# A change to a kernel

A Trainium2 kernel in Tile. Each change is traced through the code before it is run; then its result is given, and at the end why.

## The reference

~~~python
import jax, jax.numpy as jnp
from jax import lax
import numpy as np
D_MODEL = 1024
BATCH = 1
SEQ = 256
DEPTH = 1
DEC_BATCH = 1
DEC_SEQ = 1024
PAST_LEN = 128
N_META = 16
GRID_W = 64
HEAD_DIM = 64
ATTN_WIDTH = D_MODEL // 2
N_Q_HEADS = ATTN_WIDTH // HEAD_DIM
N_KV_HEADS = N_Q_HEADS // 4
Q_PER_KV = N_Q_HEADS // N_KV_HEADS
KV_WIDTH = N_KV_HEADS * HEAD_DIM
FOURIER_WIDTH = D_MODEL // 2
N_FOURIER_GROUPS = 4
FOURIER_GROUP = FOURIER_WIDTH // N_FOURIER_GROUPS
D_FF = -(-(8 * D_MODEL) // (3 * 256)) * 256
IN_WIDTH = ATTN_WIDTH + 2 * KV_WIDTH + FOURIER_WIDTH + 2 * D_MODEL
ROPE_AXIS_DIM = HEAD_DIM // 2
ROPE_THETA = 10000.0
Q_BLOCK = 128
EPS = 1e-6
kernel_name = "hybrid_fnet_gqa_axial_rope_encoder"
def rms_norm(x, g):
    xf = x.astype(jnp.float32)
    y = xf * lax.rsqrt(jnp.mean(xf * xf, axis=-1, keepdims=True) + EPS) * g.astype(jnp.float32)
    return y.astype(x.dtype)
def grid_positions(n_tokens):
    rows = n_tokens // GRID_W
    meta_row = jnp.full((N_META,), -1.0, jnp.float32)
    meta_col = jnp.arange(N_META, dtype=jnp.float32)
    tok_row = jnp.repeat(jnp.arange(rows, dtype=jnp.float32), GRID_W)
    tok_col = jnp.tile(jnp.arange(GRID_W, dtype=jnp.float32), rows)
    return jnp.concatenate([meta_row, tok_row]), jnp.concatenate([meta_col, tok_col])
def rope_1d(x, ang):
    half = ROPE_AXIS_DIM // 2
    x1, x2 = x[..., :half], x[..., half:]
    c = jnp.cos(ang)[None, :, None, :]
    s = jnp.sin(ang)[None, :, None, :]
    return jnp.concatenate([x1 * c - x2 * s, x2 * c + x1 * s], axis=-1)
def axial_rope(x, row, col):
    inv_freq = 1.0 / (ROPE_THETA ** (jnp.arange(0, ROPE_AXIS_DIM, 2, dtype=jnp.float32) / ROPE_AXIS_DIM))
    ang_r = row[:, None] * inv_freq[None, :]
    ang_c = col[:, None] * inv_freq[None, :]
    xf = x.astype(jnp.float32)
    out = jnp.concatenate([rope_1d(xf[..., :ROPE_AXIS_DIM], ang_r),
                           rope_1d(xf[..., ROPE_AXIS_DIM:], ang_c)], axis=-1)
    return out.astype(x.dtype)
def head_rms_norm(x, g):
    xf = x.astype(jnp.float32)
    y = xf * lax.rsqrt(jnp.mean(xf * xf, axis=-1, keepdims=True) + EPS) * g.astype(jnp.float32)
    return y.astype(x.dtype)
def attention_block(qb, k, v):
    scale = HEAD_DIM ** -0.5
    s = jnp.einsum('bqhgd,bshd->bhgqs', qb, k).astype(jnp.float32) * scale
    p = jax.nn.softmax(s, axis=-1).astype(v.dtype)
    return jnp.einsum('bhgqs,bshd->bqhgd', p, v)
def bidirectional_gqa(q, k, v):
    b = q.shape[0]
    out_meta = attention_block(q[:, :N_META], k, v)
    q_real = q[:, N_META:]
    n = q_real.shape[1]
    nb = n // Q_BLOCK
    q_blocks = q_real.reshape(b, nb, Q_BLOCK, N_KV_HEADS, Q_PER_KV, HEAD_DIM).swapaxes(0, 1)
    out_blocks = lax.map(lambda qb: attention_block(qb, k, v), q_blocks)
    out_real = out_blocks.swapaxes(0, 1).reshape(b, n, N_KV_HEADS, Q_PER_KV, HEAD_DIM)
    out = jnp.concatenate([out_meta, out_real], axis=1)
    return out.reshape(b, out.shape[1], ATTN_WIDTH)
def fourier_mix(f):
    b, l, _ = f.shape
    fg = f.astype(jnp.float32).reshape(b, l, N_FOURIER_GROUPS, FOURIER_GROUP)
    y = jnp.real(jnp.fft.fftn(fg, axes=(1, 3), norm='ortho'))
    return y.reshape(b, l, FOURIER_WIDTH).astype(f.dtype)
def encoder_layer(x, row, col, norm_mix_g, w_in, q_norm_g, k_norm_g, w_attn_o, w_four_o, w_out,
                  norm_ffn_g, w_ffn_in, w_ffn_out):
    b, l, _ = x.shape
    h = rms_norm(x, norm_mix_g)
    z = h @ w_in
    o0 = ATTN_WIDTH
    o1 = o0 + KV_WIDTH
    o2 = o1 + KV_WIDTH
    o3 = o2 + FOURIER_WIDTH
    o4 = o3 + D_MODEL
    q = z[..., :o0].reshape(b, l, N_Q_HEADS, HEAD_DIM)
    k = z[..., o0:o1].reshape(b, l, N_KV_HEADS, HEAD_DIM)
    v = z[..., o1:o2].reshape(b, l, N_KV_HEADS, HEAD_DIM)
    f = z[..., o2:o3]
    g_attn = jax.nn.sigmoid(z[..., o3:o4])
    g_four = jax.nn.sigmoid(z[..., o4:])
    q = axial_rope(head_rms_norm(q, q_norm_g), row, col)
    k = axial_rope(head_rms_norm(k, k_norm_g), row, col)
    q = q.reshape(b, l, N_KV_HEADS, Q_PER_KV, HEAD_DIM)
    a = bidirectional_gqa(q, k, v) @ w_attn_o
    fo = fourier_mix(f) @ w_four_o
    merged = g_attn * a + g_four * fo
    x = x + merged @ w_out
    h2 = rms_norm(x, norm_ffn_g)
    u = h2 @ w_ffn_in
    gate, up = u[..., :D_FF], u[..., D_FF:]
    x = x + (jax.nn.silu(gate) * up) @ w_ffn_out
    return x
def encode(x, meta_tokens, norm_mix_g, w_in, q_norm_g, k_norm_g, w_attn_o, w_four_o, w_out,
           norm_ffn_g, w_ffn_in, w_ffn_out, final_norm_g):
    b, n, d = x.shape
    row, col = grid_positions(n)
    meta = jnp.broadcast_to(meta_tokens.astype(x.dtype)[None], (b, N_META, d))
    h = jnp.concatenate([meta, x], axis=1)
    for layer in range(DEPTH):
        h = encoder_layer(h, row, col, norm_mix_g[layer], w_in[layer], q_norm_g[layer], k_norm_g[layer],
                          w_attn_o[layer], w_four_o[layer], w_out[layer], norm_ffn_g[layer],
                          w_ffn_in[layer], w_ffn_out[layer])
    h = rms_norm(h, final_norm_g)
    return h[:, N_META:]
def setup_inputs(seed: int = 0) -> dict:
    key = jax.random.key(seed)
    ks = jax.random.split(key, 14)
    def w(k, shape, fan_in, extra=1.0):
        return jax.random.normal(k, shape, jnp.float32) * (fan_in ** -0.5) * extra
    def gain(k, shape):
        return 1.0 + 0.02 * jax.random.normal(k, shape, jnp.float32)
    return {
        "x_prompt": jax.random.normal(ks[0], (BATCH, SEQ, D_MODEL), jnp.float32),
        "x_sample": jax.random.normal(ks[1], (DEC_BATCH, DEC_SEQ, D_MODEL), jnp.float32),
        "meta_tokens": jax.random.normal(ks[2], (N_META, D_MODEL), jnp.float32),
        "norm_mix_g": gain(ks[3], (DEPTH, D_MODEL)),
        "w_in": w(ks[4], (DEPTH, D_MODEL, IN_WIDTH), D_MODEL),
        "q_norm_g": gain(ks[5], (DEPTH, HEAD_DIM)),
        "k_norm_g": gain(ks[6], (DEPTH, HEAD_DIM)),
        "w_attn_o": w(ks[7], (DEPTH, ATTN_WIDTH, D_MODEL), ATTN_WIDTH),
        "w_four_o": w(ks[8], (DEPTH, FOURIER_WIDTH, D_MODEL), FOURIER_WIDTH),
        "w_out": w(ks[9], (DEPTH, D_MODEL, D_MODEL), D_MODEL),
        "norm_ffn_g": gain(ks[10], (DEPTH, D_MODEL)),
        "w_ffn_in": w(ks[11], (DEPTH, D_MODEL, 2 * D_FF), D_MODEL),
        "w_ffn_out": w(ks[12], (DEPTH, D_FF, D_MODEL), D_FF),
        "final_norm_g": gain(ks[13], (D_MODEL,)),
    }
def reference(x_prompt, x_sample, meta_tokens, norm_mix_g, w_in, q_norm_g, k_norm_g, w_attn_o, w_four_o,
              w_out, norm_ffn_g, w_ffn_in, w_ffn_out, final_norm_g):
    y_prompt = encode(x_prompt, meta_tokens, norm_mix_g, w_in, q_norm_g, k_norm_g, w_attn_o, w_four_o,
                      w_out, norm_ffn_g, w_ffn_in, w_ffn_out, final_norm_g)
    y_sample = encode(x_sample, meta_tokens, norm_mix_g, w_in, q_norm_g, k_norm_g, w_attn_o, w_four_o,
                      w_out, norm_ffn_g, w_ffn_in, w_ffn_out, final_norm_g)
    return (y_prompt, y_sample)
_drawn_inputs = setup_inputs
def setup_inputs(seed=0):
    import zlib
    import numpy as np
    out = dict(_drawn_inputs(seed))
    spreads = {}
    factors = {'norm_mix_g': 6.827,
     'q_norm_g': 8.0,
     'k_norm_g': 8.0,
     'norm_ffn_g': 4.168,
     'final_norm_g': 2.739}
    for name, (base, spread) in spreads.items():
        noise = np.random.default_rng([zlib.crc32(name.encode()), seed]).standard_normal(out[name].shape)
        drawn = base * np.exp(spread * noise) if base else spread * noise
        out[name] = __import__('jax').numpy.asarray(drawn.astype(out[name].dtype))
    for name, factor in factors.items():
        out[name] = (out[name] * factor).astype(out[name].dtype)
    return out
~~~

## The kernel

This version passes the check below. Parts that the changes do not touch are left out, as marked.

~~~python
from collections import deque
import numpy as np
import concourse.bacc as bacc
import concourse.bass as bass
import concourse.tile as tile
from concourse import mybir
F32 = mybir.dt.float32
F32R = mybir.dt.float32r
AF = mybir.ActivationFunctionType
ALU = mybir.AluOpType
AX = mybir.AxisListType
PSUM = bass.MemoryType.PSUM
DRAM = bass.MemoryType.DRAM
P = 128
D = 1024
KD = D // P
N_META = 16
# ... lines 18 to 20 left out
NKV = 2
# ... lines 22 to 24 left out
SEQ_S = 1024
SEQ_P = 256
LS = SEQ_S + N_META
LP = SEQ_P + N_META
SCALE = HD ** -0.5
CH_N = (512, 512, 256)
# ... lines 31 to 50 left out
NLS, NLP = 520, 136
NL = NLS + NLP
HL = NL // 2
N_SLOTS = 27
N_TRIPLES = 7
class Slots:
# ... lines 57 to 64 left out
    def get(self, name, dtype=F32, where=""):
        best = []
        if self.free:
            best.append((self.free[0][0] + (1 << 30) * (where == "t"), 2, None))
        if where != "s":
            for i, (dt, _, parts) in self.open.items():
                if dt == dtype and parts:
                    best.append((parts[0][0], 0, i))
            if self.free3:
                best.append((self.free3[0][0] + (1 << 29), 1, None))
        _, kind, i = min(best, key=lambda b: b[:2])
        if kind == 2:
            i = self.free.popleft()[1]
            return Slot(("s", i), self.tile(f"slot{i}", 1, dtype, name))
        if kind == 1:
            when, i = self.free3.popleft()
            self.open[i] = dtype, self.tile(f"three{i}", 3, dtype, name), deque((when, j) for j in range(3))
        _, t, parts = self.open[i]
        j = parts.popleft()[1]
        return Slot(("p", i, j), t[:, j * SLOT : (j + 1) * SLOT])
# ... lines 85 to 87 left out
    def put(self, *slots):
        for s in slots:
            self.clock += 1
            kind, i = s.i[:2]
            if kind == "s":
                self.free.append((self.clock, i))
            elif kind == "t":
                self.free3.append((self.clock, i))
            else:
                parts = self.open[i][2]
                parts.append((self.clock, s.i[2]))
                if len(parts) == 3:
                    del self.open[i]
                    self.free3.append((self.clock, i))
# ... lines 102 to 106 left out
    def v(self, a, b, lo=0):
# ... lines 108 to 111 left out
    for _ in gen:
# ... lines 113 to 123 left out
class Filler:
    def __init__(self, gen):
        self.gen, self.debt, self.live, self.held = gen, 0.0, True, False
    def __call__(self, cost, later=None):
        self.debt += cost
        if self.held and later:
            return
        self.held = False
        while self.live and self.debt > 0:
            try:
                cost = next(self.gen)
                if cost is None:
                    self.held = True
                    return
                self.debt -= cost
            except StopIteration:
                self.live = False
    def rest(self):
        if self.live:
            run_all(self.gen)
def chain(*gens):
    for g in gens:
        yield from g
class Kernel:
    def __init__(self, tc, nc, a, o, pools):
# ... lines 149 to 151 left out
        self.sl = Slots(big, N_SLOTS, N_TRIPLES)
# ... lines 153 to 158 left out
        self.gates = [
            [self.dram.tile([P, n], F32, name=f"gate{u}_{i}") for i, n in enumerate(CH_N)]
            for u in range(16)
        ]
# ... lines 163 to 166 left out
        self.f_d = self.dram.tile([516, NL], F32, name="f_d")
        self.fo_d = [self.dram.tile([P, 1280], F32, name=f"fo_d{i}") for i in range(8)]
    def split(self, src, n, name, lo_engine=None, where=""):
        nc = self.nc
        hi, lo = self.sl.get(name + "h", F32R, where), self.sl.get(name + "l", F32R, where)
# ... lines 172 to 174 left out
    def load_split(self, srcs, n, name, lo_engine=None, where=""):
        raw = self.sl.get(name, F32, where)
        self.nc.sync.dma_start(raw[:, :n], srcs)
        hi, lo = self.split(raw, n, name, lo_engine, where)
        self.sl.put(raw)
        return hi, lo
    def three(self, out, pairs, first=True, last=True):
        mm = self.nc.tensor.matmul
        n = len(pairs)
        for i, ((sh, slo), (mh, ml)) in enumerate(pairs):
            mm(out, sh, mh, start=first and i == 0, stop=False)
            mm(out, sh, ml, start=False, stop=False)
            mm(out, slo, mh, start=False, stop=last and i == n - 1)
# ... lines 188 to 238 left out
    def gained(self, t, ks, lo, hi, pt):
        n = hi - lo
        for part in range(2):
            for j, k in enumerate(ks):
# ... lines 243 to 246 left out
                else:
                    self.nc.vector.scalar_tensor_tensor(l, src, g, f32(h), op0=ALU.mult, op1=ALU.subtract)
    def stage_a(self, ps):
        nc, a, sl = self.nc, self.a, self.sl
        order = [(0, 0), (0, 256), (2, 0), (1, 0), (1, 256)]
        loaded = {}
        def load(i):
            if i >= len(order):
                return
            c, off = order[i]
            src = a["x_prompt"] if c == 2 else a["x_sample"]
            base = off if c == 2 else c * 512 + off
            xs = []
            for j in range(2):
                x = sl.get("x")
                nc.sync.dma_start(x[:, :D], src[base + j * P : base + (j + 1) * P, :])
                xs.append(x)
            loaded[i] = xs
        wf = []
        def load_w():
            if len(wf) < 4:
                wf.append(self.load_split(a["w_f"][len(wf)], D, "wf", nc.vector))
# ... lines 269 to 272 left out
        def tiles(i):
            c, off = order[i]
# ... lines 275 to 277 left out
            for x in loaded.pop(i):
# ... lines 279 to 281 left out
                hs.append(h)
            run_all(self.transpose_pair(hs, self.hT[c], off, ps, f"x{i}"))
            sl.put(*hs)
        def meta():
            self.norm(xm, hm, None, N_META, "m")
            pt = ps.tile([P, 512], F32, tag="tr", name="mtr")
            for k in range(KD):
                nc.tensor.transpose(
                    pt[:, k * N_META : (k + 1) * N_META], hm[:N_META, k * P : (k + 1) * P], self.ident[:N_META, :N_META]
# ... lines 291 to 293 left out
        def fgemm(c, lo, hi):
            n = hi - lo
            for g in range(4):
                wh, wl = wf[g]
                pf = ps.tile([P, 512], F32, tag="mm", name=f"f{c}_{g}")
                self.three(
# ... lines 300 to 305 left out
                if c < 2:
                    b = N_META + 512 * c + lo
                    nc.scalar.copy(self.fT[g][:, b : b + n], pf[:, :n])
                else:
                    b = (g % 2) * 272
                    fp = self.fTp[g // 2]
                    nc.scalar.copy(fp[:, b + N_META : b + 272], pf[:, :256])
                    nc.vector.tensor_copy(fp[:, b : b + N_META], pf[:, 256:272])
                    nc.vector.tensor_copy(self.fT[g][:, :N_META], pf[:, 256:272])
        load(0)
        raw = sl.get("wf")
        nc.sync.dma_start(raw[:, :D], a["w_f"][0])
# ... lines 318 to 321 left out
        with self.tc.manual_schedule(engines={E.PE, E.Activation, E.DVE, E.Pool}):
            x0, x1 = loaded.pop(0)
            h0, h1 = sl.get("h"), sl.get("h")
            ss = self.small.tile([P, 2], F32, tag="ss2", name="ss2")
            nc.scalar.activation(h0[:, :D], x0[:, :D], AF.Square, accum_out=ss[:, 0:1])
            nc.vector.scalar_tensor_tensor(
                h1[:, :D], x1[:, :D], 1.0, x1[:, :D], op0=ALU.mult, op1=ALU.mult, accum_out=ss[:, 1:2]
# ... lines 329 to 332 left out
            for x, h, i in ((x0, h0, 0), (x1, h1, 1)):
                r = self.rstd(ss[:, i : i + 1], 1, 1.0 / D, EPS, f"x0{i}")
                nc.vector.tensor_scalar(h[:, :D], x[:, :D], r[:, 0:1], None, op0=ALU.mult)
            wf.append(self.split(raw, D, "wf"))
            sl.put(raw, x0, x1, rows)
# ... lines 338 to 341 left out
        load(1)
# ... lines 343 to 345 left out
        load(2)
        xm, hm = sl.get("xm"), sl.get("hm")
        nc.sync.dma_start(xm[:N_META, :D], a["meta_tokens"])
        fgemm(0, 0, 256)
        tiles(2)
        meta()
        load(3)
        fgemm(0, 256, 512)
        tiles(3)
        load(4)
        fgemm(2, 0, 272)
        tiles(4)
        fgemm(1, 0, 512)
# ... lines 359 to 371 stand in the diff
            if half == 0:
                units[i] = sl.get("wgh", F32R), sl.get("wgl", F32R)
            hi, lo = units[i]
            s = slice(half * 512, (half + 1) * 512)
            nc.scalar.copy(hi[:, s], raws[i][:, s])
            lo_engine.tensor_tensor(lo[:, s], raws[i][:, s], f32(hi[:, s]), op=ALU.subtract)
            if half:
# ... lines 379 to 385 stand in the diff
            nc.scalar.dma_start(self.gates[u][c][:], st[:, :n])
        def do(work):
            if self.later is None:
                work()
            else:
                self.later.append(work)
        load(0)
        need(0, 0)
# ... lines 394 to 400 stand in the diff
                pg = self.mm[0].tile([P, 512], F32, tag=self.mm[1], name=f"g{u}_{c}")
                for k in range(KD):
                    s = slice(k * P, (k + 1) * P)
                    self.three(
                        pg[:, :n], [((wh[:, s], wl[:, s]), self.hpair(self.hT[c], k, 0, n))], k == 0, k == KD - 1
                    )
                    if c == chunks[0] and k == 1:
                        do(lambda i=i: need(i + 1, 0))
                    if c == chunks[0] and k == 4:
                        do(lambda i=i: (need(i + 1, 1), load(i + 2)))
                    if k == KD - 1:
                        do(lambda u=u, c=c, n=n, pg=pg: out(u, c, n, pg))
                    yield 3 * n / 2.4
            sl.put(wh, wl)
    def fourier(self, ps):
        nc, a, sl = self.nc, self.a, self.sl
# ... lines 417 to 419 left out
        def fold(src, b, L, e, eb, o, ob, eng):
            h = L // 2
            eng.tensor_tensor(
                e[:, eb + 1 : eb + h], src[:, b + 1 : b + h], src[:, b + L - 1 : b + h : -1], op=ALU.add
            )
            eng.tensor_tensor(
                o[:, ob + 1 : ob + h], src[:, b + 1 : b + h], src[:, b + L - 1 : b + h : -1], op=ALU.subtract
# ... lines 427 to 430 left out
        for g in range(4):
            b = (g % 2) * 521
            fold(self.fT[g], 0, LS, E[g // 2], b, O[g // 2], b, nc.vector)
            fold(self.fTp[g // 2], (g % 2) * 272, LP, Ep, g * 137, Op, g * 137, nc.vector)
# ... lines 435 to 438 left out
        def chan(seq):
            n_tot = 521 if seq == "s" else 137
            nt = -(-n_tot // P)
            ue = [sl.get("ue", F32R) for _ in range(-(-nt // 2))]
            uo = [sl.get("uo", F32R) for _ in range(-(-nt // 2))]
            for j in range(nt):
# ... lines 445 to 459 left out
                for base, w, src in ((0, 64, ev[:, :, :64]), (256, 1, ev[:, :, 64:65])):
                    hv = u.v(4, w, b + base)[:m]
                    lv = u.v(4, w, b + 260 + base)[:m]
                    nc.scalar.copy(hv, src)
# ... lines 464 to 466 left out
                nc.scalar.copy(u[:m, b : b + 256], po[:m, :256])
# ... lines 468 to 471 left out
        for j, m in enumerate((P, 9)):
# ... lines 473 to 492 left out
        def store(kind, p, st, lo, n):
            row = {"e": p * P, "o": 256 + p * P, "4": 512}[kind]
            m = 4 if kind == "4" else P
            nc.sync.dma_start(self.f_d[row : row + m, lo : lo + n], st[:m, :n])
        ms = [P, 9]
        for kind, p in kinds:
# ... lines 499 to 501 left out
            self.three(
                pf[:rows, :NLP],
                [
                    (u_of(kind, p, up, j, m), (tp[j][:m, tb : tb + NLP], tp[j][:m, tb + NLP : tb + 2 * NLP]))
                    for j, m in enumerate(ms)
                ],
            )
            st = self.small.tile([P, 512], F32, tag="stage", name=f"fps{kind}{p}")
            nc.vector.tensor_copy(st[:rows, :NLP], pf[:rows, :NLP])
            store(kind, p, st, NLS, NLP)
# ... lines 512 to 520 left out
        for i, (kind, p) in enumerate(kinds):
# ... lines 522 to 525 left out
            st = sl.get("fst")
# ... lines 527 to 555 left out
        nc, sl = self.nc, self.sl
# ... lines 557 to 588 left out
    def kv_pass(self, ps):
        nc, a, sl = self.nc, self.a, self.sl
# ... lines 591 to 602 left out
        for c, off, rows, t in self.TILES[10:] + self.TILES[8:10] + self.TILES[:8]:
# ... lines 604 to 618 left out
            V = self.V[t].rearrange("p (g x d) -> p g x d", g=2, x=2)
# ... lines 620 to 644 left out
        nc, a, sl = self.nc, self.a, self.sl
# ... lines 646 to 679 left out
    def attention(self, ps, tiles, tag_s, tag_v):
        nc, sl = self.nc, self.sl
        units = [(t, g) for t in tiles for g in range(NKV)]
# ... lines 683 to 689 left out
        class Second:
            def __init__(me, t, g, ps4, slots):
# ... lines 692 to 694 left out
                me.keys.append((self.V[10], N_META, n * P))
# ... lines 696 to 698 left out
            def turn(me):
# ... lines 700 to 704 left out
                nc.scalar.copy(pT[:rows, :512], pt[:rows, :])
# ... lines 706 to 708 left out
                late.append((me, me.j, pT))
# ... lines 710 to 713 left out
        def product():
# ... lines 715 to 718 left out
            V, rows, _ = me.keys[j]
# ... lines 720 to 726 left out
            nc.scalar.copy(aos[:, :512], me.pv[:])
# ... lines 728 to 736 left out
        def turns(k):
            for me, ready in list(queue):
                if n < ready:
                    return
                for _ in range(-(-me.left() // (2 * (ready + 4 - n) - k))):
# ... lines 742 to 745 left out
        for i, (t, g) in enumerate(units):
            if g == 0:
                load_q(tiles.index(t) + 1)
            if t < 8:
                seq, L, cuts = "s", LS, (0, 264, 776, LS)
            else:
                seq, L, cuts = "p", LP, (0, LP)
            per = SLOT // L
            ps4, slots = [], []
            for h in range(4):
# ... lines 756 to 759 left out
                for lo, hi in zip(cuts, cuts[1:]):
# ... lines 761 to 766 left out
                nc.vector.tensor_reduce(nb, S[:, base : base + L], axis=AX.X, op=ALU.max, negate=True)
# ... lines 768 to 770 left out
                if h % per == 0:
                    slots.append(sl.get("p"))
                p = slots[-1][:, (h % per) * L : (h % per + 1) * L]
                self.last_exp = nc.scalar.activation(p, S[:, base : base + L], AF.Exp, bias=nb, accum_out=total)
                yield "end" if i + 1 == len(units) else seq, 0, False
                def scale(p=p, rc=rc, total=total):
                    nc.vector.reciprocal(rc, total)
                    nc.vector.tensor_scalar(p, p, rc, None, op0=ALU.mult)
                ps4.append(p)
                turns(1)
                yield "end" if i + 1 == len(units) else seq, 0 if queue else 1000, True
                n += 1
            if g == NKV - 1:
                sl.put(q.pop(t))
                if t == tiles[-1]:
                    sl.put(*self.kv_slots[:6])
            queue.append((Second(t, g, ps4, slots), n + 1))
        scale()
        while queue:
            for half in range(2):
                turns(half)
# ... lines 792 to 796 left out
    def fourier_out(self):
        nc, a, sl = self.nc, self.a, self.sl
        self.free_hT(self.hT[1])
        self.free_hT(self.hT[2])
        raws, units, gates = {}, {}, {}
        def do(work):
            if self.later is None:
                work()
            else:
                self.later.append(work)
        def load(i):
            if i < 8:
                raws[i] = sl.get("wmf")
                nc.sync.dma_start(raws[i][:, :512], a["w_mf"][i])
# ... lines 811 to 820 stand in the diff
            w = raws.pop(i)
            vec = nc.vector.tensor_tensor
            vec(w[:, :256], w[:, :256], w[:, 512:768], op=ALU.add)
            vec(w[:, 256:512], w[:, 768:1024], w[:, 256:512], op=ALU.subtract)
            u = units[i] = sl.get("wmf2", F32R)
# ... lines 826 to 841 stand in the diff
            h, l = sl.get("fh", F32R), sl.get("fl", F32R)
            nc.scalar.copy(h[:, :NL], r[:, :NL])
            nc.gpsimd.tensor_tensor(l[:, :NL], r[:, :NL], f32(h[:, :NL]), op=ALU.subtract)
            sl.put(r)
            fh.append(h)
# ... lines 847 to 912 stand in the diff
        do(lambda: sl.put(*fh, *fl, x64, y64))
    def load_af(self, c):
        nc, sl = self.nc, self.sl
        n = CH_N[c]
        per = 1024 // n
        out = self.af[c] = []
        pieces = [(self.a_d[c], j) for j in range(4 // per)]
        loaded = {}
        def load(i):
            if i == len(pieces):
                return
            srcs, j = pieces[i]
            loaded[i] = [sl.get("af") for _ in srcs]
            for src, raw in zip(srcs, loaded[i]):
                nc.sync.dma_start(
                    raw.v(per, n), src[:][j * per * P : (j + 1) * per * P, :].rearrange("(k p) n -> p k n", p=P)
                )
        load(0)
        yield 1
        for i in range(len(pieces)):
            load(i + 1)
            raws = loaded.pop(i)
            if len(raws) == 2:
                r, x = (r[:, :1024] for r in raws)
                nc.vector.tensor_tensor(r, r, x, op=ALU.add)
            out.append(self.split(raws[0], 1024, "af", nc.vector, "t"))
            sl.put(*raws)
            yield 1
    def merge(self, chunks, then):
        nc, a, sl = self.nc, self.a, self.sl
        raws, units = {}, {}
        first = 0 in chunks
        def load(i):
            if i == 8:
                return
            wa = None
            if first:
                wa = sl.get("wm")
                nc.sync.dma_start(wa[:, :512], a["w_ma"][i])
            gts = []
            for c in chunks:
# ... lines 954 to 962 stand in the diff
            wa, units[i] = raws.pop(i)
            if first:
                hl = sl.get("wm2", F32R, "t")
                nc.scalar.copy(hl[:, :512], wa[:, :512])
                nc.vector.tensor_tensor(hl[:, 512:1024], wa[:, :512], f32(hl[:, :512]), op=ALU.subtract)
                sl.put(wa)
                self.wm.append(hl)
            for c, gt in zip(chunks, units[i]):
# ... lines 971 to 976 stand in the diff
        need(0)
        af = self.af
        if not first:
            for c in chunks:
                if c not in af:
                    run_all(self.load_af(c))
        for c in chunks:
# ... lines 984 to 991 stand in the diff
            if i == 7:
                next(then)
            for c, gt in zip(chunks, gts):
                n = CH_N[c]
                mh, ml = self.M[c]
                per = 1024 // n
                if i % per == 0:
                    where = "s" if c else "t"
                    mh.append(sl.get(f"mh{c}", F32R, where))
                    ml.append(sl.get(f"ml{c}", F32R, where))
                pm = self.mm[0].tile([P, 512], F32, tag=self.mm[1], name=f"m{c}{i}")
                for k in range(4):
                    w = hl[:, k * P : (k + 1) * P], hl[:, 512 + k * P : 512 + (k + 1) * P]
                    mv = tuple(af[c][k // per][x][:, (k % per) * n : (k % per + 1) * n] for x in range(2))
                    self.three(pm[:, :n], [(w, mv)], k == 0, k == 3)
                    yield 3 * n / 2.4
                nc.vector.tensor_tensor(gt[:, :n], pm[:, :n], gt[:, :n], op=ALU.mult)
                nc.vector.tensor_tensor(gt[:, :n], gt[:, :n], gt[:, n : 2 * n], op=ALU.add)
                b = (i % per) * n
                nc.scalar.copy(mh[-1][:, b : b + n], gt[:, :n])
                nc.vector.tensor_tensor(ml[-1][:, b : b + n], gt[:, :n], f32(mh[-1][:, b : b + n]), op=ALU.subtract)
                sl.put(gt)
            if not first:
                sl.put(hl)
        for c in chunks:
            for h, l in af[c]:
                sl.put(h, l)
    def w_out(self, tiles, ps, then=None, apart=False):
        nc, a, sl = self.nc, self.a, self.sl
        units = {}
        def need(i):
            if i < 8 and i not in units:
                engine = nc.vector if i in DVELO else nc.gpsimd
                units[i] = self.load_split(a["w_out"][i], 1024, "wo", engine, "s")
        def left(t, k):
            c = t // 4
            n = CH_N[c]
# ... lines 1029 to 1031 left out
        def product(acc, t, kk, w):
            self.three(
# ... lines 1034 to 1038 left out
        def add(t, half, acc):
            X = self.X[t][:, half * 512 : (half + 1) * 512]
            nc.vector.tensor_tensor(X, X, acc[:], op=ALU.add)
            if half:
                nc.sync.dma_start(self.x_d[t][:], self.X[t][:, :D])
        need(0)
        yield 0
        for half in range(2):
            acc = [
                ps[0].tile([P, 512], F32, tag="out" if i < 4 else "in", name=f"wo{t}{half}")
                for i, t in enumerate(tiles)
            ]
            if half and apart:
                need(7)
                next(then)
                for ti, t in enumerate(tiles):
                    for kk in range(4):
                        product(acc[ti], t, kk, units[4 + kk])
                        yield 1300
                    add(t, half, acc[ti])
                for kk in range(4):
                    sl.put(*units.pop(4 + kk))
                continue
            for kk in range(4):
                i = half * 4 + kk
                need(i + 1)
                if apart and kk >= 2:
                    need(i + 3)
                if i == XLOAD:
                    for t in tiles:
                        x = sl.get(f"X{t}", F32, "s")
                        src, base = (a["x_prompt"], (t - 8) * P) if t >= 8 else (a["x_sample"], t * P)
                        nc.sync.dma_start(x[:, :D], src[base : base + P, :])
# ... lines 1072 to 1074 left out
                w = units.pop(i)
                for ti, t in enumerate(tiles):
# ... lines 1077 to 1079 left out
            for ti, t in enumerate(tiles):
                add(t, half, acc[ti])
# ... lines 1082 to 1094 left out
    def h2_norm(self, tiles, gf):
        for t in tiles:
            if t not in self.h2:
                h = self.h2[t] = self.sl.get("h2", F32, "s")
                self.norm(self.X[t], h, gf, P, f"n2{t}")
                self.sl.put(self.X.pop(t))
    def second_norm(self, u, v, chunk, off, gf, ps):
        nc, sl = self.nc, self.sl
        self.h2_norm((u, v), gf)
        hs = [self.h2.pop(t) for t in (u, v)]
        yield LAG
        def turn(i, half):
            pt = ps.tile([P, 512], F32, tag="in", name=f"h2{u}{i}{half}")
# ... lines 1108 to 1111 left out
        def put(op, src):
            if (chunk, op) not in self.left:
                self.left_op(chunk, op)
            h, l, n, bh, bl = self.left[chunk, op]
            hv, lv = (x.v(4, n, b)[:, :, off : off + P] for x, b in ((h, bh), (l, bl)))
            sv = src.rearrange("p (k c) -> p k c", k=4)
            nc.scalar.copy(hv, sv)
            nc.vector.tensor_tensor(lv, sv, f32(hv), op=ALU.subtract)
# ... lines 1120 to 1142 left out
    def ffn_units(self):
        nc, a, sl = self.nc, self.a, self.sl
        raws = {}
        def load(e, x):
            if e < len(STEPS):
                raw = raws[e, x] = sl.get("wi", F32, "s")
                nc.sync.dma_start(raw[:, :1024], a["w_fi"][2 * STEPS[e][0] + x])
# ... lines 1150 to 1178 left out
    def ffn_in(self, ps, units, side, then):
        nc, sl = self.nc, self.sl
# ... lines 1181 to 1183 left out
        def need(n):
            while len(ahead) < n:
                w = next(units, None)
                if w is None:
                    return
                ahead.append(w)
        vec = nc.vector.tensor_tensor
        p5, gate = {}, {}
        for e, (f, chunks) in enumerate(STEPS):
# ... lines 1193 to 1254 left out
    def ffn_out(self, ps):
        nc, a, sl = self.nc, self.a, self.sl
# ... lines 1257 to 1259 left out
        order = [(j, k) for j in range(7) for k in ks]
        raws, left, right, w, loaded, late = {}, {}, {}, {}, set(), deque()
        def load(i):
            if i >= len(order) or i in loaded:
                return
            loaded.add(i)
            j, k = order[i]
            raws[i] = sl.get("act")
            nc.sync.dma_start(raws[i][:, :640], self.act_d[j][k][:])
            if j < 2:
                w[k, j] = sl.get("wfo")
                nc.sync.dma_start(w[k, j][:, :D], a["w_fo"][k + j * NH])
        def add(out, x, y):
            vec(out, x, y, op=ALU.add)
        def need(i):
            if i >= len(order) or i in left:
                return
            j, k = order[i]
            b11, b12 = w[k, 0][:, :512], w[k, 0][:, 512:1024]
            if j > 1:
                b21, b22 = w[k, 1][:, :512], w[k, 1][:, 512:1024]
            if j == 1:
                add(b11, b11, b12)
            if j == 3:
                add(b11, b11, b22)
            if j == 4:
                add(b12, b12, b22)
            src = (b11, b11, b21 if j > 1 else None, b11, b12, b22 if j > 1 else None, b21 if j > 1 else None)[j]
            raw = raws.pop(i)
            left[i] = [sl.get("act2", F32R) for _ in range(2)]
            for x, (lo, n) in zip(left[i], ((0, 384), (384, 256))):
                nc.scalar.copy(x[:, :n], raw[:, lo : lo + n])
                vec(x[:, n : 2 * n], raw[:, lo : lo + n], f32(x[:, :n]), op=ALU.subtract)
            sl.put(raw)
            r = right[i] = sl.get("wfo2", F32R)
            nc.scalar.copy(r[:, :512], src)
            vec(r[:, 512:1024], src, f32(r[:, :512]), op=ALU.subtract)
            if j == 4:
                add(b21, b21, b11)
                sl.put(w[k, 0])
            if j == 6:
                sl.put(w[k, 1])
# ... lines 1302 to 1309 left out
        def product(acc, i, t, lo=0, hi=512):
# ... lines 1311 to 1318 left out
        def load_x(half):
            for t in halves[half]:
                X[t] = sl.get("X2")
                nc.sync.dma_start(X[t][:, :D], self.x_d[t][:])
        def parts():
            slots = [sl.get("sums") for _ in range(3)]
            return [slots[t // 2][:, t % 2 * 512 : t % 2 * 512 + 512] for t in range(5)]
        gl = self.load_gain("final_norm_g")
        for i in range(3):
            load(i)
        for i in range(2):
            need(i)
        yield
        u2, t5 = parts(), parts()
        for j in range(7):
            acc = {}
            for kk in range(NH):
                i = j * NH + kk
                lead = LEAD[j]
                for x in range(lead + 2):
                    load(i + x)
                for x in range(lead + 1):
                    need(i + x)
# ... lines 1342 to 1351 left out
                if j < 6:
                    sl.put(*left.pop(i), right.pop(i))
# ... lines 1354 to 1363 left out
        for lo, hi in THIRDS[1:]:
# ... lines 1365 to 1371 left out
    def ffn_sum(self, j, t, acc, X, halves, u2, t5, gl, late):
        vec = self.nc.vector.tensor_tensor
        x1, x2 = (X.get(h[t]) for h in halves)
        if j == 0:
            self.nc.scalar.copy(u2[t], acc[:])
        elif j == 1:
            self.nc.scalar.copy(t5[t], acc[:])
# ... lines 1379 to 1390 left out
        elif j == 5:
# ... lines 1392 to 1394 left out
            late.append((halves[0][t], x1))
# ... lines 1396 to 1403 left out
    def finish_part(self, t, X, y, p, gl):
# ... lines 1405 to 1410 left out
        def gain(lo, hi):
            nc.vector.tensor_tensor(X[:, lo:hi], X[:, lo:hi], gl[:, lo:hi], op=ALU.mult)
        if i:
            gain(*THIRDS[i - 1])
        if i == 2:
            nc.vector.tensor_reduce(self.sums[:, 3:4], self.sums[:, :3], axis=AX.X, op=ALU.add)
            gain(*p)
            r = self.rstd(self.sums[:, 3:4], 1, 1.0 / D, EPS, f"fin{t}")
            nc.vector.tensor_scalar(y[:, :512], X[:, :512], r[:, 0:1], None, op0=ALU.mult)
# ... lines 1420 to 1422 left out
    def finish(self, t, X, gl):
        y = self.sl.get("y")
        self.norm(X, y, gl, P, f"fin{t}")
        self.store(t, y, 0, D, self.nc.sync)
        self.sl.put(y, X)
    def psum(self, name, tags):
        return PsumPools(self.tc, name, tags)
    def build(self):
        sl = self.sl
        with self.psum("pa", {"tr": 3, "mm": 4}) as ps:
# ... lines 1433 to 1440 stand in the diff
                    if i == start:
                        next(then)
                    yield cost
            weave(ahead(self.fourier(ps), QSTART, q_pass), gates, 1.1)
            weave(ahead(q_pass, KVSTART, kv_pass), gates, 1.1)
# ... lines 1446 to 1452 stand in the diff
        units = self.ffn_units()
        w1 = self.w_out((4, 6, 5, 7), ps_e, units, True)
        w02 = self.w_out((0, 2, 1, 3, 8, 9), ps_e, w1)
        m12 = self.merge([1, 2], w02)
        m0 = self.merge([0], m12)
        with self.psum("pd", {"S": (1, 1536), "tr": 2, "pv": 1, "g": 2}) as ps:
            E = mybir.EngineType
            self.mm = ps, "g"
            with self.tc.manual_schedule(engines={E.PE, E.Activation, E.DVE}):
                later = self.later = deque()
                for kind, more, slack in self.attention(ps, [8, 9] + list(range(8)), "S", "pv"):
                    while slack and later:
                        later.popleft()()
                    gates(self.FILL[kind] + more, later)
# ... lines 1467 to 1473 stand in the diff
            for _ in af:
                gates(1300)
            gates.rest()
        with self.psum("pe", {"in": 4, "out": 4}) as ps:
            self.mm = ps, "in"
            ps_e.append(ps)
            run_all(m0)
            run_all(m12)
            gf = self.load_gain("norm_ffn_g")
            run_all(w02)
            self.left, self.h2 = {}, {}
            pairs = [self.second_norm(u, v, i >= 3, i % 3 * P, gf, ps) for i, (u, v) in enumerate(PAIRS)]
            early = chain(*pairs[:3])
# ... lines 1487 to 1492 left out
            self.ffn_in(ps, units, chain(*pairs[3:]), out)
# ... lines 1494 to 1512 left out
def tables():
# ... lines 1514 to 1518 left out
    def pos(L, nt, ls):
        n = np.arange(nt * P)[:, None]
        ang = 2 * np.pi * ((n * ls[None]) % L) / L
        keep = (n <= L // 2) * (L ** -0.5)
        return np.cos(ang) * keep, np.sin(ang) * keep
    for s, x in zip("cs", pos(LS, 5, np.arange(1, 521))):
        t["pos_" + s] = np.concatenate(parts(x), axis=1).reshape(5, P, 1040)
    cp, sp = pos(LP, 2, np.arange(1, NLP + 1))
# ... lines 1527 to 1535 left out
    t["rope_m"] = rope(np.full(N_META, -1), np.arange(N_META))
    return {k: np.ascontiguousarray(v, dtype=np.float32) for k, v in t.items()}
def layout(x_prompt, x_sample, meta_tokens, norm_mix_g, w_in, q_norm_g, k_norm_g, w_attn_o, w_four_o, w_out,
# ... lines 1539 to 1541 left out
    def units(m):
# ... lines 1543 to 1549 left out
    w4 = A(w_four_o)[0].reshape(4, P, D)
    ea, eb, oa, ob = (np.zeros((4, 64, D), np.float32) for _ in range(4))
# ... lines 1552 to 1555 left out
    fa = np.concatenate([ea, oa]).reshape(512, D)
    fb = np.concatenate([eb, ob]).reshape(512, D)
    wo = A(w_out)[0]
    wfi = A(w_ffn_in)[0]
    ug, uu = units(wfi[:, :D_FF]), units(wfi[:, D_FF:])
    d = {
# ... lines 1562 to 1568 left out
        "w_f": units(w[:, 768:1280]),
        "w_g": units(w[:, 1280:]),
        "w_q": rows(w[:, :512], 2),
        "w_kv": rows(w[:, 512:768], 4),
        "w_ma": units(A(w_attn_o)[0]),
        "w_mf": units(fa),
        "w_64": w4[:, 64],
        "w_mb": units(fb),
        "w_out": np.concatenate([rows(wo[:, :512], 2), rows(wo[:, 512:], 2)]),
        "w_fi": np.stack([ug, uu], axis=1).reshape(2 * NF, P, D),
        "w_fo": A(w_ffn_out)[0].reshape(NF, P, D),
    }
    return {k: np.ascontiguousarray(v) for k, v in d.items()}
def kernel(**inputs):
# ... lines 1583 to 1587 left out
    o = {
        "y_prompt": nc.dram_tensor("y_prompt", (SEQ_P, D), F32, kind="ExternalOutput").ap(),
        "y_sample": nc.dram_tensor("y_sample", (SEQ_S, D), F32, kind="ExternalOutput").ap(),
    }
    with tile.TileContext(nc) as tc:
        with (
            tc.tile_pool(name="const", bufs=1) as const,
            tc.tile_pool(name="small", bufs=2) as small,
            tc.tile_pool(name="dram", bufs=1, space=DRAM) as dram,
# ... lines 1597 to 1602 left out
~~~

## The check

Each version is built for the chip and then run in the instruction-level simulator with its race detector on. The run must end, and the outputs must be finite and agree with the reference within bounds. A version can fail by a data race, a semaphore race, a deadlock, NaN or inf, wrong values, a read of memory that it has not written, or a refusal by the build. The simulator fills memory that was never written with NaN and refuses most reads of bytes that still belong to an earlier tile. Tile gives a tile its slot at its first write; tiles of one tag take their slots in the order in which the code first writes them, while other ready work may be reordered; a deadlock over slots is found when the kernel is built. The race detector takes semaphore waits and drains, with what follows from them, as order. Queue order serves between TensorE's matmuls and transposes, except in the row-tile case below; on another engine it does not order a compute instruction's write after an earlier compute instruction's read, whatever the distance. It also counts as data races, when nothing orders them, two engines on one PSUM bank and 32-partition quadrant, reads included; two matmuls from different row tiles of one tiling mode into one bank and quadrant; and two Pool instructions in which different Q7 cores both read or both write the same 16 partitions, the cores being counted from each operand's start partition. A wait on an engine's compute instruction covers its earlier compute instructions. Most reads of SBUF or PSUM bytes last written under another tensor's name are refused, padding included.

## Change 1, to the kernel above

~~~diff
--- before.py
+++ after.py
@@ -359,13 +359,13 @@
         for h, l in wf:
             sl.put(h, l)
     FILL = {"s": 480, "p": 300, "end": 640, "drain": 900}
-    def gate_gen(self, order, chunks, lo_engine):
+    def gate_gen(self, order, lo_engine):
         nc, a, sl = self.nc, self.a, self.sl
         raws, units = {}, {}
         def load(i):
             if i < len(order):
                 raws[i] = sl.get("wg")
-                nc.sync.dma_start(raws[i][:, :D], a["w_g"][order[i]])
+                nc.sync.dma_start(raws[i][:, :D], a["w_g"][order[i][0]])
         def need(i, half):
             if i >= len(order):
                 return
@@ -379,7 +379,7 @@
                 sl.put(raws.pop(i))
         def out(u, c, n, pg):
             st = self.small.tile([P, 512], F32, tag="stage", name=f"gs{u}_{c}")
-            if u < 8:
+            if u < 8 or c == 2:
                 nc.scalar.copy(st[:, :n], pg[:, :n])
             else:
                 nc.scalar.activation(st[:, :n], pg[:, :n], AF.Sigmoid)
@@ -394,7 +394,7 @@
         need(0, 1)
         load(1)
         yield 0
-        for i, u in enumerate(order):
+        for i, (u, chunks) in enumerate(order):
             wh, wl = units.pop(i)
             for c in chunks:
                 n = CH_N[c]
@@ -811,10 +811,9 @@
                 nc.sync.dma_start(raws[i][:, 512:1024], a["w_mb"][i])
         def load_gates(i):
             if i < 8:
-                gates[i] = sl.get("fg"), sl.get("fgp")
-                for c in range(3):
-                    b, n = 512 * (c % 2), CH_N[c]
-                    nc.sync.dma_start(gates[i][c // 2][:, b : b + n], self.gates[8 + i][c][:])
+                gates[i] = sl.get("fg")
+                for c in range(2):
+                    nc.sync.dma_start(gates[i][:, 512 * c : 512 * (c + 1)], self.gates[8 + i][c][:])
         def need(i):
             if i >= 8:
                 return
@@ -826,16 +825,16 @@
             nc.scalar.copy(u[:, :512], w[:, :512])
             vec(u[:, 512:1024], w[:, :512], f32(u[:, :512]), op=ALU.subtract)
             sl.put(w)
-        raw = [sl.get("fr") for _ in range(4)]
-        for k, r in enumerate(raw):
-            nc.sync.dma_start(r[:, :NL], self.f_d[k * P : (k + 1) * P, :])
+        load(0)
         tails = [(sl.get("x64r"), sl.get("x64", F32R), self.f_d[512:516, :], NL, 32)]
         tails.append((sl.get("y64r"), sl.get("y64", F32R), a["w_64"], D, 64))
         for r, t, src, n, _ in tails:
             nc.gpsimd.memset(f32(t[:68, :n]), 0.0)
             for b in (0, 32, 64):
                 nc.sync.dma_start(r[b : b + 4, :n], src)
-        load(0)
+        raw = [sl.get("fr") for _ in range(4)]
+        for k, r in enumerate(raw):
+            nc.sync.dma_start(r[:, :NL], self.f_d[k * P : (k + 1) * P, :])
         yield 0
         fh, fl = [], []
         def part(r):
@@ -847,66 +846,68 @@
             fl.append(l)
         def tail(r, t, n, lo):
             for b in (0, 32, 64):
-                nc.scalar.copy(t[b : b + 4, :n], r[b : b + 4, :n])
+                (nc.gpsimd.tensor_copy if b else nc.scalar.copy)(t[b : b + 4, :n], r[b : b + 4, :n])
             x = slice(lo, lo + 4)
             nc.gpsimd.tensor_tensor(t[x, :n], r[x, :n], f32(t[x, :n]), op=ALU.subtract)
             sl.put(r)
+        x64, y64 = tails[0][1], tails[1][1]
+        for r, t, _, n, lo in tails:
+            do(lambda r=r, t=t, n=n, lo=lo: tail(r, t, n, lo))
+            yield None
+        do(lambda: need(0))
         load(1)
         load_gates(0)
-        do(lambda: need(0))
-        for r, t, _, n, lo in tails:
-            do(lambda r=r, t=t, n=n, lo=lo: tail(r, t, n, lo))
-        x64, y64 = tails[0][1], tails[1][1]
         for r in raw:
+            yield None
             do(lambda r=r: part(r))
-        yield 1500
+        yield None
         for i in range(8):
             for half in range(2):
                 c = slice(half * HL, (half + 1) * HL)
                 pp = []
                 for odd in range(2):
                     pm = self.mm[0].tile([P, 512], F32, tag=self.mm[1], name=f"fo{i}{half}{odd}")
-                    if odd == 0:
-                        nc.tensor.matmul(
-                            pm[:, :HL], y64[:68, i * P : (i + 1) * P], x64[:68, c], start=True, stop=False
-                        )
                     for k in range(2 * odd, 2 * odd + 2):
                         u = units[i]
                         w = u[:, k * P : (k + 1) * P], u[:, 512 + k * P : 512 + (k + 1) * P]
-                        self.three(
-                            pm[:, :HL], [(w, (fh[k][:, c], fl[k][:, c]))], odd == 1 and k == 2, k % 2 == 1
-                        )
+                        self.three(pm[:, :HL], [(w, (fh[k][:, c], fl[k][:, c]))], k % 2 == 0, k == 3)
+                        if k == 1:
+                            nc.tensor.matmul(
+                                pm[:, :HL], y64[:68, i * P : (i + 1) * P], x64[:68, c], start=False, stop=True
+                            )
                         yield 3 * HL / 2.2
-                    pp.append(pm)
+                    if odd == 0:
+                        st, sd = sl.get("fst"), sl.get("fsd")
+                    def copy(st=st, pm=pm, odd=odd):
+                        nc.scalar.copy(st[:, 512 * odd : 512 * odd + HL], pm[:, :HL])
+                    do(copy)
+                    if odd == 0:
+                        yield None
                 if half == 0:
                     do(lambda i=i: (need(i + 1), load(i + 2), load_gates(i + 1)))
-                def out(i=i, half=half, pp=pp):
-                    st, sd = sl.get("fst"), sl.get("fsd")
-                    nc.scalar.copy(st[:, :HL], pp[0][:, :HL])
-                    nc.scalar.copy(st[:, 512 : 512 + HL], pp[1][:, :HL])
+                def out(i=i, half=half, st=st, sd=sd):
                     spans = [(1, HL, LS, 0, 0)]
                     if half:
                         spans = [(1 + HL, NLS - HL, LS, 0, 0), (1, NLP, LP, NLS - HL, SEQ_S)]
                     for l, n, L, b, t0 in spans:
+                        def gated(d, t):
+                            if L == LS:
+                                nc.gpsimd.tensor_tensor(d, d, gates[i][:, t : t + n], op=ALU.mult)
+                            nc.sync.dma_start(self.fo_d[i][:, t0 + t : t0 + t + n], d)
+                        mid = l + n - 1 == L // 2
+                        x, y = st[:, b : b + n], st[:, 512 + b : 512 + b + n]
                         skip = max(0, N_META - l)
-                        x, y = st[:, b : b + n], st[:, 512 + b : 512 + b + n]
-                        d = sd[:, b + skip : b + n]
+                        n -= skip
+                        d = sd[:, b + skip : b + skip + n]
                         nc.gpsimd.tensor_tensor(d, x[:, skip:], y[:, skip:], op=ALU.add)
-                        g = gates[i][L == LP]
-                        t = l + skip - N_META
-                        nc.gpsimd.tensor_tensor(d, d, g[:, t : t + n - skip], op=ALU.mult)
-                        t += t0
-                        nc.sync.dma_start(self.fo_d[i][:, t : t + n - skip], d)
-                        n -= l + n - 1 == L // 2
+                        gated(d, l + skip - N_META)
+                        n += skip - mid
                         d = sd[:, 512 + b : 512 + b + n]
                         nc.gpsimd.tensor_tensor(d, x[:, n - 1 :: -1], y[:, n - 1 :: -1], op=ALU.subtract)
-                        t = L - (l + n - 1) - N_META
-                        nc.gpsimd.tensor_tensor(d, d, g[:, t : t + n], op=ALU.mult)
-                        t += t0
-                        nc.sync.dma_start(self.fo_d[i][:, t : t + n], d)
+                        gated(d, L - (l + n - 1) - N_META)
                     sl.put(st, sd)
                     if half:
-                        sl.put(*gates.pop(i))
+                        sl.put(gates.pop(i))
                 do(out)
                 yield None
             do(lambda i=i: sl.put(units.pop(i)))
@@ -954,9 +955,18 @@
                 n = CH_N[c]
                 gt = sl.get("gt")
                 nc.sync.dma_start(gt[:, :n], self.gates[i][c][:])
-                nc.sync.dma_start(gt[:, n : 2 * n], self.fo_d[i][:, 512 * c : 512 * c + n])
+                if c == 2:
+                    nc.sync.dma_start(gt[:, 512:768], self.gates[8 + i][c][:])
                 gts.append(gt)
             raws[i] = wa, gts
+        def load_fo(i):
+            if i == 8:
+                return
+            for c, gt in zip(chunks, raws[i][1] if i in raws else units[i]):
+                n = CH_N[c]
+                nc.sync.dma_start(gt[:, n : 2 * n], self.fo_d[i][:, 512 * c : 512 * c + n])
+                if c == 2:
+                    nc.gpsimd.tensor_tensor(gt[:, n : 2 * n], gt[:, n : 2 * n], gt[:, 512:768], op=ALU.mult)
         def need(i):
             if i == 8:
                 return
@@ -971,6 +981,8 @@
                 n = CH_N[c]
                 with self.tc.issue_after(self.last_exp.ins):
                     nc.scalar.activation(gt[:, :n], gt[:, :n], AF.Sigmoid)
+                    if c == 2:
+                        nc.scalar.activation(gt[:, 512:768], gt[:, 512:768], AF.Sigmoid)
         if first:
             self.wm = []
         load(0)
@@ -984,8 +996,10 @@
             self.M[c] = [], []
         load(1)
         yield 0
+        load_fo(0)
         for i in range(8):
             need(i + 1)
+            load_fo(i + 1)
             if i < 6:
                 load(i + 2)
             hl, gts = self.wm[i], units.pop(i)
@@ -1433,8 +1447,8 @@
             self.stage_a(ps)
         with self.psum("pb", {"mm": 4, "tr": 2, "g": 2}) as ps:
             self.mm = ps, "g"
-            four = self.gate_gen(range(8, 16), [0, 1, 2], self.nc.vector)
-            gates = chain(self.gate_gen(range(8), [0], self.nc.vector), four)
+            order = [(u, [0]) for u in range(8)] + [(u, [0, 1]) for u in range(8, 16)]
+            gates = self.gate_gen(order, self.nc.vector)
             q_pass, kv_pass = self.q_pass(ps), self.kv_pass(ps)
             def ahead(main, start, then):
                 for i, cost in enumerate(main):
@@ -1446,7 +1460,8 @@
             weave(kv_pass, gates, 1.1)
             run_all(gates)
             self.free_hT(self.hT[0])
-            gates = Filler(chain(self.gate_gen(range(8), [1, 2], self.nc.gpsimd), self.fourier_out()))
+            order = [x for u in range(8) for x in ((u, [1, 2]), (u + 8, [2]))]
+            gates = Filler(chain(self.gate_gen(order, self.nc.gpsimd), self.fourier_out()))
             next(gates.gen)
         self.M, self.X, self.af = {}, {}, {}
         ps_e = []
@@ -1467,7 +1482,7 @@
                 while later:
                     later.popleft()()
                 self.later = None
-            af = self.load_af(0)
+            af = chain(self.load_af(0), self.load_af(2))
             next(af)
             gates(1300)
             next(m0)
~~~

### Trace

1. The hunks in order.
- `gate_gen` takes (u, chunks) pairs; `load` uses `order[i][0]`.
- `out` copies raw values for `c == 2`, with no Sigmoid.
- `load_gates` takes one slot `fg` (columns 0 to 1023) instead of two.
- `load(0)` and the `fr` loads swap places.
- `tail` puts the rows 32 and 64 copies on Pool; the starting work is spread over `yield None`.
- In the product loop the 68-row matmul moves to k == 1, the PSUM copies run per `odd`, and `st, sd` are taken at trace time.
- `gated` multiplies only for `L == LS`.
- `merge` loads `gates[8 + i][2]` into `gt[:, 512:768]`; the fo load moves to `load_fo`, with a Pool multiply for c == 2; a second Sigmoid is added.
- `build` has new orders, and `load_af(2)` is chained after `load_af(0)`.

2. Is every gate tile written before it is read? The first order gives u 0..7 chunk 0 and u 8..15 chunks 0, 1. The second gives u 0..7 chunks [1, 2] and u+8 chunk [2]. That is 8+16+16+8 = 48 tiles, each once. `self.free_hT(self.hT[0])` comes after all 16 chunk-0 units. hT[1] and hT[2] are freed at the head of `fourier_out`, which the chain enters after the second `gate_gen`.

3. Can the shorter single-chunk unit outrun deferred work? A c == 2 step costs 3*256/2.4 = 320. `later` is flushed on the yield with slack True, so two calls fit between flushes: 960 for "s", 600 for "p", plus 1000 only if `queue` is empty. `need(i + 1, 0)` is deferred at k == 1 and `units.pop(i + 1)` comes 7 resumptions later; `need(i + 1, 1)` at k == 4 precedes its first reader (next unit, k == 4) by 8. An ordinary "s" window runs 3 or 4 steps. The empty-queue case holds in the first unit, on a prompt tile, where 1600 makes 5 steps at most, and begins on c == 1 steps of 640. After that each new `Second` is appended with `ready = n + 1`, so `queue` is filled when the next unit begins. "end" gives 1280, four steps. The drain lines are left out; its printed cost is 900, three steps of 320 a call at most.

4. PSUM tag `g` has two buffers in the attention phase. A third `pg` would be first written 9 resumptions after an unflushed `out`, beyond the windows of step 3. In `fourier_out`, `do(copy)` for odd 0 is followed by `yield None`. `Filler` sets `held`, and `if self.held and later: return` stops until the copy is emitted. The odd 1 copy and `out` also end at a `yield None`. No matmul is placed ahead of the copy that frees its bank.

5. Accumulation. For odd 0: k = 0 starts, k = 1 has `last` False, then the 68-row matmul has `start=False, stop=True`. For odd 1: k = 2 starts and k = 3 stops. Every group starts on its own first matmul, and each group has its own PSUM tile. The sum holds the same terms as before.

6. `gated` reads `n` late: does it see the proper value? Half 0, LS: l = 1, n = 328, skip 15, so n = 313 and the first store covers t 0..312. Then n = 328 with mid False; t = 1040-328-16 = 696, covering 696..1023. Half 1: l = 329, n = 192, mid True (520 = L//2); forward 313..504, then n = 191, t = 505, covering 505..695. All 1024 columns are covered once, inside the 1024-column `fg`. LP: n = 121 at t 0..120, then n = 135 at 121..255, ungated, written at 1024 onward. Both calls occur at once with `L`, `t0` and `i` current.

7. Prompt gating in `merge`: `gt` has 0:256 attention gate, 256:512 fo, 512:768 Fourier gate, all disjoint within a slot that already takes 1024 columns. In program order `need(i)` emits both Sigmoids, then `load_fo(i)` emits the DMA and the Pool multiply. For i = 0: `need(0)`, yield, `load_fo(0)`, with `units[0]` present. In the loop, `need(i + 1)` then `load_fo(i + 1)`; at i = 7 both return on 8. `units.pop(i)` takes an entry whose fo was already loaded. Prompt columns get sigmoid(gate)*fo once, sample columns once in `fourier_out`.

8. Are fo_d reads early? `next(m0)` stops at `yield 0`, before `load_fo(0)`; `run_all(m0)` follows `gates.rest()`. m12 is entered at m0's i == 7, also afterwards. Every store to `fo_d` is therefore traced first, and Tile tracks the DRAM tiles.

9. `load_af(2)`: one piece (per = 4); it fills `self.af[2]`, so `if c not in af` skips it and `af[c][k // 4]` is valid. Its prompt outputs come from tiles 8 and 9, traced first in attention. Two slots are held through m0. At m0: wm 8, M 8, af 4+2, a few gates and loads, about 28 of 27+21 = 48 slots visible. m12 held these two anyway. The `fg` pair becomes a single slot. A full total cannot be formed from the printed lines.

10. Pool copies in `tail`. `gpsimd.memset(f32(t[:68, :n]))` starts at partition 0, so core 2 writes partition 32 and core 4 writes 64. `gpsimd.tensor_copy(t[32:36])` starts at 32, so by start-partition counting core 0 writes there. Previously the ACT copy stood between memset and subtract and carried a wait. Is the new write after write ordered? The Trainium skill's GPSIMD reference says consecutive Pool instructions are no barrier between cores, and asks for a semaphore wait where one reads partitions that a different core wrote in the preceding one. Both writes overlap in bytes on one tracked tile, and Tile tracks WAW dependencies and generates the semaphores for them; queue order alone would not do. The printed lines do not show the emitted wait, so a residue of doubt remains. The following subtract starts at the same partition as the copy, and reads what it wrote, also a tracked dependency.

11. Operands: `tensor_copy` on Pool is SBUF to SBUF, fp32 into F32R, the output type that Pool subtracts already produce in `part`. Rounding on that copy keeps `r - t` as the low part. The `merge` multiply and `gated` are SBUF only. The raw gate copy from PSUM is on ScalarE. Nothing here gives Pool a PSUM operand.

12. `later` ending: after attention it is flushed and set to None, so `do` acts at once, and `gates(1300)` with `later=None` clears `held`. If `gate_gen` runs past attention (about 82 µs of work against roughly 75 µs of filler), it merely continues there with immediate work. `run_all` ignores the yielded None.

13. Weighing. Coverage, gating, accumulation and deferral close. The riskiest new access is the Pool copy over the Pool memset, closed by Tile's WAW tracking of `t`; a data race is the leading alternative, with an unseen slot shortage behind it. The forecast is a pass.

Verdict before the run: it passes the check (chance of passing: 73 in 100).

### Result

The version passed the check.

## Why change 1 passed

A near version produced NaN or inf:

~~~text
NonfiniteError: fo_d1_224 has 25472 nan elements, 38.8671875%
~~~

From that version to this one:

~~~diff
--- before.py
+++ after.py
@@ -956,9 +956,16 @@
                 gt = sl.get("gt")
                 nc.sync.dma_start(gt[:, :n], self.gates[i][c][:])
-                nc.sync.dma_start(gt[:, n : 2 * n], self.fo_d[i][:, 512 * c : 512 * c + n])
                 if c == 2:
                     nc.sync.dma_start(gt[:, 512:768], self.gates[8 + i][c][:])
                 gts.append(gt)
             raws[i] = wa, gts
+        def load_fo(i):
+            if i == 8:
+                return
+            for c, gt in zip(chunks, raws[i][1] if i in raws else units[i]):
+                n = CH_N[c]
+                nc.sync.dma_start(gt[:, n : 2 * n], self.fo_d[i][:, 512 * c : 512 * c + n])
+                if c == 2:
+                    nc.gpsimd.tensor_tensor(gt[:, n : 2 * n], gt[:, n : 2 * n], gt[:, 512:768], op=ALU.mult)
         def need(i):
             if i == 8:
@@ -977,5 +984,4 @@
                     if c == 2:
                         nc.scalar.activation(gt[:, 512:768], gt[:, 512:768], AF.Sigmoid)
-                        nc.gpsimd.tensor_tensor(gt[:, n : 2 * n], gt[:, n : 2 * n], gt[:, 512:768], op=ALU.mult)
         if first:
             self.wm = []
@@ -991,6 +997,8 @@
         load(1)
         yield 0
+        load_fo(0)
         for i in range(8):
             need(i + 1)
+            load_fo(i + 1)
             if i < 6:
                 load(i + 2)
~~~

The place most easily broken is the read of `fo_d` in `merge`. `build` calls `next(m0)` before `gates.rest()`, and that trip runs `load(0)` and `load(1)` before `yield 0`. How far the filler has traced `fourier_out` by then is a matter of pacing.

The near version still issued the `fo_d` DMA inside `load`. Its message fits to the column: `fo_d1` read over `0:512` is 128 * 512 = 65536 elements, and 25472 / 128 = 199 columns. Unit 1, half 0, forward, stores columns 0 to 312; 512 - 313 = 199. So the stores of half 1 of unit 1 had not been traced when `load(1)` read the tile.

Dependencies follow the order in which the code traces accesses, so no wait could serve a store traced later. The rule comes from the code and the check: a read must be traced after the writes that it needs.

Now `load_fo(0)` stands after `yield 0`, and `run_all(m0)` follows `gates.rest()`. Every `fo_d` store is traced first.

The earlier passing kernel had the same early read. Its filler carried eight chunk-2 units fewer (8 * 8 * 320 = 20480), so likely units 0 and 1 were already complete; not run separately.

On a chip. No chip run of this version is shown, and a pass in the simulator leaves that open.

The trace in hindsight. The forecast was right. Step 8 decided it: `next(m0)` stops at `yield 0` before `load_fo(0)`, and all `fo_d` stores are traced earlier.

Step 12 is false in "roughly 75 µs of filler". The gates cost 81920, and the near run had traced unit 1, half 0: twelve steps of about 447 more. The code after a step runs only while debt is left, so more than 87 µs had been granted; without the one `gates(1300)`, that is about 86 µs or more in attention. The drain lines, left out, likely supply part of the rest.

Step 3 also leaned on those lines and on how `queue` empties. Its "3 or 4 steps" for an "s" window is one too many: a call leaves no debt over in `gate_gen`, so 960 / 320 gives 3 at most, an error on the safe side. Step 9's slot total was partial. The pass settles, for the simulator, the Pool copy over the memset in step 10 and the slot doubt.

To carry over. To be safe when a change moves work into a paced generator, check every read that another generator traces before its first `yield`: the stores that it needs must be traced earlier, best by a line of code such as `gates.rest()` and not by pacing alone.
